# A change to a kernel

A Trainium2 kernel in raw Bass. Each change is traced through the code before it is run; then its result is given, and at the end why.

## The inputs

From the reference program:

~~~python
D_MODEL = 1024
BATCH = 1
SEQ = 256
DEPTH = 2
DEC_BATCH = 1
DEC_SEQ = 64
PAST_LEN = 512
CHUNK = 64
POOL_WINDOWS = (2, 4, 8, 16)
N_POOL_GROUPS = len(POOL_WINDOWS)
POOL_GW = D_MODEL // N_POOL_GROUPS
POOL_BUF = max(POOL_WINDOWS) - 1
WINDOW = 128
N_BACK = WINDOW // CHUNK
HEAD_DIM = 64
N_HEADS = D_MODEL // HEAD_DIM
N_KV_HEADS = 4
GROUP = N_HEADS // N_KV_HEADS
D_FF = 7 * D_MODEL // 2
N_EXPERTS = 8
TOP_K = 2
PLE_DIM = 256
EPS = 1e-6
N_A = DEPTH // 2
N_B = DEPTH - N_A
N_DENSE = (DEPTH + 1) // 2
N_MOE = DEPTH // 2
NEG = -1e30
kernel_name = 'yoco_pool_swa_sink_stream_step'
_drawn_inputs = setup_inputs
def setup_inputs(seed: int = 0) -> dict:
    key = jax.random.key(seed)
    ks = iter(jax.random.split(key, 40))
    f32 = jnp.float32
    def nrm(shape, scale=1.0):
        return jax.random.normal(next(ks), shape, f32) * scale
    kv_buf = _kv_buf_len()
    kvw = N_KV_HEADS * HEAD_DIM
    qw = N_HEADS * HEAD_DIM
    return {
        'x_prompt': nrm((BATCH, SEQ, D_MODEL)),
        'x_sample': nrm((DEC_BATCH, DEC_SEQ, D_MODEL)),
        'state_pool': nrm((N_A, DEC_BATCH, POOL_BUF, D_MODEL)),
        'cache_k': nrm((DEC_BATCH, kv_buf, N_KV_HEADS, HEAD_DIM)),
        'cache_v': nrm((DEC_BATCH, kv_buf, N_KV_HEADS, HEAD_DIM)),
        'p_prompt': nrm((DEPTH, BATCH, SEQ, PLE_DIM)),
        'p_sample': nrm((DEPTH, DEC_BATCH, DEC_SEQ, PLE_DIM)),
        'g_mix': 1.0 + nrm((DEPTH, D_MODEL), 0.05),
        'g_ffn': 1.0 + nrm((DEPTH, D_MODEL), 0.05),
        'g_ple': 1.0 + nrm((DEPTH, D_MODEL), 0.05),
        'g_kv': 1.0 + nrm((D_MODEL,), 0.05),
        'g_final': 1.0 + nrm((D_MODEL,), 0.05),
        'w_pool': nrm((N_A, N_POOL_GROUPS, POOL_GW, POOL_GW), POOL_GW ** -0.5),
        'pool_scale': 1.0 + nrm((N_A, D_MODEL), 0.1),
        'w_q': nrm((N_B, D_MODEL, qw), D_MODEL ** -0.5),
        'b_q': nrm((N_B, qw), 0.02),
        'w_k': nrm((D_MODEL, kvw), D_MODEL ** -0.5),
        'b_k': nrm((kvw,), 0.02),
        'w_v': nrm((D_MODEL, kvw), D_MODEL ** -0.5),
        'b_v': nrm((kvw,), 0.02),
        'w_o': nrm((N_B, qw, D_MODEL), qw ** -0.5),
        'sinks': nrm((N_B, N_HEADS), 0.5),
        'w1_dense': nrm((N_DENSE, D_MODEL, D_FF), D_MODEL ** -0.5),
        'w3_dense': nrm((N_DENSE, D_MODEL, D_FF), D_MODEL ** -0.5),
        'w2_dense': nrm((N_DENSE, D_FF, D_MODEL), D_FF ** -0.5),
        'w_router': nrm((N_MOE, D_MODEL, N_EXPERTS), D_MODEL ** -0.5),
        'b_router': nrm((N_MOE, N_EXPERTS), 0.01),
        'w1_moe': nrm((N_MOE, N_EXPERTS, D_MODEL, D_FF), D_MODEL ** -0.5),
        'w3_moe': nrm((N_MOE, N_EXPERTS, D_MODEL, D_FF), D_MODEL ** -0.5),
        'w2_moe': nrm((N_MOE, N_EXPERTS, D_FF, D_MODEL), D_FF ** -0.5),
        'w_ple_proj': nrm((DEPTH, PLE_DIM, D_MODEL), PLE_DIM ** -0.5),
        'w_ple_gate': nrm((DEPTH, D_MODEL, D_MODEL), D_MODEL ** -0.5),
    }
def setup_inputs(seed=0):
    import zlib
    import numpy as np
    out = dict(_drawn_inputs(seed))
    spreads = {}
    factors = {'g_ple': 2.957, 'b_q': 8.0, 'b_k': 3.053, 'sinks': 34.518, 'b_router': 4.858, 'b_v': 2.674}
    for name, (base, spread) in spreads.items():
        noise = np.random.default_rng([zlib.crc32(name.encode()), seed]).standard_normal(out[name].shape)
        drawn = base * np.exp(spread * noise) if base else spread * noise
        out[name] = __import__('jax').numpy.asarray(drawn.astype(out[name].dtype))
    for name, factor in factors.items():
        out[name] = (out[name] * factor).astype(out[name].dtype)
    return out
~~~

## The kernel

This version passes the check below. Parts that the changes do not touch are left out, as marked.

~~~python
import concourse.bass as bass
from concourse import mybir
from contextlib import ExitStack
F32 = mybir.dt.float32
F32R = mybir.dt.float32r
BF16 = mybir.dt.bfloat16
I32 = mybir.dt.int32
U32 = mybir.dt.uint32
ALU = mybir.AluOpType
ACT = mybir.ActivationFunctionType
AX = mybir.AxisListType
P = 128
D, TP, TS = 1024, 256, 64
T = TP + TS
KC = D // P
# ... lines 16 to 39 left out
SEQ = [("g", 0), ("u", 0)]
# ... lines 41 to 57 left out
def build(nc, A):
    ctx = ExitStack()
    with ctx:
# ... lines 61 to 64 left out
        PS = ctx.enter_context(nc.psum_tensor("PS", [P, 8, 512], F32))
        raw = sb("raw", [P, NRAW, UNIT])
        Sh, Sl = sb("Sh", [P, NSPL, UNIT], F32R), sb("Sl", [P, NSPL, UNIT], F32R)
        NA = 12 * T
        Ah, Al = sb("Ah", [P, NA], F32R), sb("Al", [P, NA], F32R)
# ... lines 70 to 110 left out
        y_dram = nc.dram_tensor("y_dram", (T + P, D), F32, kind="Internal").ap()
        rows_dram = nc.dram_tensor("rows_dram", (T, D), F32, kind="Internal").ap()
        cnt = sb("cnt", [1, 4])
        extra = sb("extra", [1, 1], I32)
        def view(t, a, n, k=None):
            v = t[:, a:a + n]
            return v if k is None else v.rearrange("p (k n) -> p k n", k=k)
        sq3 = view(sq, 0, KC * T, KC)
        Ah3, Al3 = view(Ah, 0, KC * T, KC), view(Al, 0, KC * T, KC)
        PA = (KC * T, 3072)
        xrows, hrows = view(G, 0, 3 * D, 3), view(G, 3 * D, 3 * D, 3)
        gB = view(G, 6 * D, D)
        steady, first = view(G, 7 * D, 4 * BAND, 4), view(G, 7 * D + 4 * BAND, 4 * BAND, 4)
        tail, head = view(G, 7 * D + 8 * BAND, 4 * TS, 4), view(G, 7 * D + 8 * BAND + 4 * TS, 16)
        ssq, std3, rs = view(st, 16, 3), view(st, 19, 3), view(st, 22, 3)
        sg, gmt = view(sq, 0, 2 * T, 2), view(sq, 2 * T, 2 * T, 2)
        rstd2 = rstd[:, None, :].broadcast_to([P, 2, T])
        def operand(a, s, c):
            return view(a, KC * T + T * c, T) if s == 3 and c < 3 else view(a, T * c, T)
        guT = view(G, 0, FC * T, FC)
        GUOFF = [2 * T * n for n in (5, 0, 1, 2, 5, 0, 2, 5)]
        sig, gtm, ep3s = view(G, 0, 2 * T, 2), view(G, 2 * T, 2 * T, 2), (view(G, 4 * T, KC * T, KC), sq3)
        xw, yrows = view(G, 4 * T, KC * T, KC), view(G, 12 * T, 3 * D, 3)
# ... lines 134 to 136 left out
        qT = view(G, 0, KC * T, KC)
        kTt = view(G, KC * T, 2 * NKEY, 2)
        vv = view(G, KC * T + 2 * NKEY, 1024, 4)
        pb0 = KC * T + 2 * NKEY + 1024
        pp = view(G, pb0, 4 * 384, 4)
        psm = view(G, pb0 + 4 * 384, 512, 2)
        vT = view(sq, 0, 2 * T, 2)
        pTr = view(sq, 0, 2048, 4)
        hrow = view(G, pb0, 3 * D, 3)
        xrow = view(G, FC * T - D, D)
        yrow = view(G, pb0 - 640, D)
        yback = view(G, FC * T - 4 * D, 3 * D, 3)
        sgm, gum = view(G, 0, 1024, 2), view(G, 1024, 1024, 2)
        yout = hT[:, :, :].rearrange("p k t -> p (k t)")[:, 0:1024]
        xgh, xgl = view(Ah, 0, KC * P, KC), view(Al, 0, KC * P, KC)
        gth, gtl = view(Ah, 1024, 1024, 8), view(Al, 1024, 1024, 8)
# ... lines 153 to 167 left out
        h_ready, hh_ready, hl_ready = sem("h_ready"), sem("hh_ready"), sem("hl_ready")
# ... lines 169 to 179 left out
        hrow_done, hrow_ready = sem("hrow_done"), sem("hrow_ready")
        ixs_ready, ixn_ready, empty_ready = sem("ixs_ready"), sem("ixn_ready"), sem("empty_ready")
        rows_stored, xrow_loaded, ix_ready, sn_ready, fetch_begun = sem("rows_stored"), sem("xrow_loaded"), sem("ix_ready"), sem("sn_ready"), sem("fetch_begun")
        msilu_done, gum_ready, t_done, th_ready, tl_ready = (sem(n) for n in ("msilu_done", "gum_ready", "t_done", "th_ready", "tl_ready"))
        P_ready, gath_done, xh_ready, xl_ready, slots_done, gs_ready = (sem(n) for n in (
            "P_ready", "gath_done", "xh_ready", "xl_ready", "slots_done", "gs_ready"))
# ... lines 186 to 193 left out
        def _(sp):
            def load(q, src, r=0):
                if q >= NRAW:
                    sp.wait_ge(lo_ready, r * NRAW + (q - NRAW + 1))
                if not isinstance(r, int):
                    sp.sem_inc(slots_freed, 1)
# ... lines 200 to 280 left out
        def _(pool):
# ... lines 282 to 300 left out
                                        pattern=[[1, BAND]], channel_multiplier=-1))
                if g == 0:
                    pool.wait_ge(inv_ready, 1)
                    pool.affine_select(out=head, in_=inv[:, :], compare_op=ALU.is_ge, fill=0.0, base=0,
                                       pattern=[[1, 16]], channel_multiplier=-1).then_inc(head_ready, 1)
            pool.iota(iota[:, :], pattern=[[1, T]], base=0, channel_multiplier=0,
                      allow_small_or_imprecise_dtypes=True).then_inc(consts, 1)
            pool.iota(slot[:, :], pattern=[[0, 1]], base=0, channel_multiplier=1,
                      allow_small_or_imprecise_dtypes=True).then_inc(consts, 1)
            pool.iota(tg[:, :, 0], pattern=[[0, 3]], base=0, channel_multiplier=1,
                      allow_small_or_imprecise_dtypes=True).then_inc(consts, 1)
            pool.iota(tg[:, :, 1], pattern=[[P, 3]], base=-T, channel_multiplier=0,
                      allow_small_or_imprecise_dtypes=True).then_inc(consts, 1)
            pool.wait_ge(consts, 4)
            pool.affine_select(out=tri[:, :], in_=ones[:, :], compare_op=ALU.is_gt, fill=0.0, base=0,
                               pattern=[[1, P]], channel_multiplier=-1).then_inc(consts, 1)
            pool.memset(rt[:, 2, 2:4], -1.0).then_inc(consts, 1)
            pool.memset(onesb[:, :], 1.0).then_inc(consts, 1)
            pool.wait_ge(consts, 11)
            pool.tensor_copy(trib[:, :], tri[:, :]).then_inc(consts, 1)
            pool.wait_ge(consts, 12)
            pool.memset(lg[:, :, :], 0.0).then_inc(consts, 1)
            pool.wait_ge(hrows_ready, 3)
            pool.dma_start(A["pool_prompt"], hrows[P - HIST:P, 1, :]).then_inc(pool_stored, 16)
            pool.dma_start(A["pool_sample"], hrows[TS - HIST:TS, 2, :]).then_inc(pool_stored, 16)
            pool.wait_ge(unit_done, Q_PROJ + 1)
            pool.memset(xrow, 0.0).then_inc(consts, 1)
            pool.wait_ge(consts, NCONST + 2)
            for t in range(4):
                r = TS if t == 2 else P
                a = P * t - (P - TS if t == 3 else 0)
                pool.dma_start(y_dram[a:a + r, :], xrow[0:r, :]).then_inc(y_summed, 16)
            def gather_rows(count):
                pool.wait_ge(ix_ready, count)
                pool.sem_inc(fetch_begun, 1)
                pool.indirect_dma_start(xrow, None, rows_dram, bass.IndirectOffsetOnAxis(ix[:, 0:1], 0)).then_inc(xrow_loaded, 16)
            pool.wait_ge(rs_ready, 1)
            pool.tensor_copy(tg[:, :, 5], rsc[:, :]).then_inc(rpart_ready, 1)
            pool.wait_ge(rpart_ready, 1)
            pool.tensor_tensor(rrest[:, :], rsc[:, :], tg[:, :, 5], ALU.subtract).then_inc(rpart_ready, 1)
            pool.wait_ge(rpart_ready, 2)
            pool.tensor_copy(tg[:, :, 6], rrest[:, :]).then_inc(rpart_ready, 1)
            pool.wait_ge(rpart_ready, 3)
            pool.tensor_tensor(tg[:, :, 7], rrest[:, :], tg[:, :, 6], ALU.subtract).then_inc(rpart_ready, 1)
            pool.wait_ge(rows_stored, 96)
            pool.wait_ge(y_summed, 64)
            gather_rows(1)
            pool.wait_ge(gate_ready, 1)
            pool.tensor_copy(gpart[:, :, :, 0], gate[:, :, :]).then_inc(gpart_ready, 1)
            pool.wait_ge(gpart_ready, 1)
            pool.tensor_tensor(grest[:, :, :], gate[:, :, :], gpart[:, :, :, 0], ALU.subtract).then_inc(gpart_ready, 1)
            pool.wait_ge(gpart_ready, 2)
            pool.tensor_copy(gpart[:, :, :, 1], grest[:, :, :]).then_inc(gpart_ready, 1)
            pool.wait_ge(gpart_ready, 3)
            pool.tensor_tensor(gpart[:, :, :, 2], grest[:, :, :], gpart[:, :, :, 1], ALU.subtract).then_inc(gpart_ready, 1)
            pool.wait_ge(routed, 1)
            m = pool.value_load(extra[0:1, 0:1], min_val=0, max_val=2)
            with pool.Fori(0, m * NE + (NE - 1)) as i:
                pool.wait_ge(gath_done, i * 2 + 2)
                gather_rows(i + 2)
                pool.wait_ge(ixs_ready, i + 1)
                pool.wait_ge(y_ready, i * 2 + 4)
                pool.sem_inc(fetch_begun, 1)
                pool.indirect_dma_start(y_dram, bass.IndirectOffsetOnAxis(ixs[:, 0:1], 0), yrow, None,
                                        compute_op=ALU.add).then_inc(y_summed, 16)
            end = m * (NE * RND) + (NE - 1) * RND
            q = Q_MOE + NU + 3
            pool.wait_ge(lo_ready, end * NRAW + q)
            for half in range(2):
# ... lines 370 to 375 left out
        def _(act):
            act.sem_inc(sq_ready, KC)
            act.sem_inc(std_ready, 1)
            act.sem_inc(silu_done, 2)
            act.sem_inc(y_ready, 2)
            def hi(q, r=0):
# ... lines 382 to 384 left out
                for o in (0, UNIT // 2):
                    nc.scalar.activation(Sh[:, q % NSPL, o:o + UNIT // 2], raw[:, q % NRAW, o:o + UNIT // 2], ACT.Copy).then_inc(hi_ready, 1)
# ... lines 387 to 401 left out
            def weighted(g, k, c0, c1):
                out = hT if k == 4 else xw
                for c in range(c0, c1):
                    act.wait_ge(x_ready, KC * (k - 1) + c + 1)
                    nc.scalar.activation(out[:, c, :], xT[:, c, :], ACT.Copy, scale=vec[:, g, c:c + 1]).then_inc(h_ready, 1)
            def high_g(s, g, k, c0=0, c1=KC):
                for c in range(c0, c1):
                    act.wait_ge(x_ready, KC * (k - 1) + (c | (k == 1)) + 1)
                    nc.scalar.activation(operand(Ah, s, c), xT[:, c, :], ACT.Copy, scale=vec[:, g, c:c + 1]).then_inc(hh_ready, 1)
# ... lines 411 to 419 left out
            for c in range(KC):
                act.wait_ge(band_done, c + 1)
                nc.scalar.activation(Ah3[:, c, :], PS[:, c, 0:T], ACT.Copy).then_inc(hh_ready, 1)
# ... lines 423 to 434 left out
            def high_gu(d, src):
                o = GUOFF[d]
                nc.scalar.activation(view(Ah, o, 2 * T), src, ACT.Copy).then_inc(gh_ready, 1)
# ... lines 438 to 465 left out
            nc.scalar.activation(view(Ah, PA[0], 2 * T), pT[:, :], ACT.Copy).then_inc(ph_ready, 1)
            def embedding(layer, q, n):
# ... lines 468 to 472 left out
                nc.scalar.activation(ep3s[layer][:, c, :], PS[:, EBANK[n] if layer else c, 0:T], ACT.Copy).then_inc(eple_ready, 1)
            def gate_phase(layer, k, s, g, q, r, ahead):
# ... lines 475 to 499 left out
                if layer:
# ... lines 501 to 504 left out
                    for t in range(3):
                        r = TS if t == 2 else P
                        act.wait_ge(hrow_done, 7 + t)
                        nc.scalar.activation(yrows[0:r, t, 0:512], PS[0:r, t, :], ACT.Copy, scale=rsc[0:r, t:t + 1]).then_inc(yfirst_ready, 1)
# ... lines 509 to 534 left out
            nc.scalar.activation(view(Ah, PA[1], 2 * T), pT[:, :], ACT.Copy).then_inc(ph_ready, 1)
# ... lines 536 to 555 left out
            def high_o(j):
                act.wait_ge(pv_done, j + 1)
                nc.scalar.activation(Ah3[:, j, :], PS[:, PVBANK[j % 2], 0:T], ACT.Copy).then_inc(oh_ready, 1)
# ... lines 559 to 565 left out
            for j in range(KC):
                if 1 <= j < KC - 1:
                    exps(j + 1)
                for n in range(2):
                    act.wait_ge(pT_done, 2 * j + n + 1)
                    nc.scalar.activation(pTr[:, 2 * (j % 2) + n, :], PS[:, 5 + n, :], ACT.Copy).then_inc(pT_ready, 1)
                if j:
                    high_o(j - 1)
            high_o(KC - 1)
            hi(Q_O + 2)
            table(ACT.Sqrt)
            hi(Q_O + 3)
            def row_copy(t, half):
                r, o = TS if t == 2 else P, 512 * half
                act.wait_ge(hrow_done, 3 * half + t + 1)
                nc.scalar.activation(hrow[0:r, t, o:o + 512], PS[0:r, RBANK[t], :], ACT.Copy).then_inc(hrow_ready, 1)
            for u in range(4):
                for c in (2 * u, 2 * u + 1):
                    squares(4, c, c + 1)
                    weighted(G_FFN1, 4, c, c + 1)
                    if c == 6:
                        for t in range(3):
                            row_copy(t, 0)
                if u < 2:
                    hi(Q_O + u + 4)
            act.wait_ge(part_logits, 1)
            nc.scalar.activation(std[:, :], PS[:, 7, 0:T], ACT.Copy).then_inc(part_moved, 1)
            row_copy(0, 1)
            root_columns(4)
            row_copy(1, 1)
            row_copy(2, 1)
            table(ACT.Exp)
            act.wait_ge(top_ready, 1)
            nc.scalar.activation(rt[:, :, 1], rt[:, :, 0], ACT.Exp).then_inc(gexp_ready, 1)
            table(ACT.Silu)
            def high_x(hf, count):
                act.wait_ge(gath_done, count)
                nc.scalar.activation(view(Ah, 512 * hf, 512), PS[:, 1 + 3 * hf, :], ACT.Copy).then_inc(xh_ready, 1)
            hi(Q_O + 6)
            for n in range(KC - 1):
                embedding(1, Q_EMB, n)
            high_x(0, 1)
            high_x(1, 2)
            embedding(1, Q_EMB, KC - 1)
            hi(Q_O + 7)
            act.wait_ge(routed, 1)
            m = act.value_load(extra[0:1, 0:1], min_val=0, max_val=2)
            def turn(at, last):
                def high_t(b):
                    act.wait_ge(t_done, at(NBK) + (b + 1))
                    nc.scalar.activation(view(Ah, 1024 + 512 * (b % 2), 512), PS[:, 0, :], ACT.Copy).then_inc(th_ready, 1)
                for n in range(NU):
                    kind, b = SEQ[n // 2]
                    if n % 2 and kind == "g":
                        if b == 0:
                            act.wait_ge(gs_ready, at(1) + 1)
                        act.wait_ge(unit_done, at(NU) + (Q_MOE + n + 1))
                        nc.scalar.activation(sgm[:, b % 2, :], PS[:, 2 + 2 * (b % 2), :], ACT.Silu, scale=gs[:, 1:2]).then_inc(msilu_done, 1)
                    if n % 2 == 0 and kind == "u" and b:
                        high_t(b - 1)
                    if n == NU - 4:
                        if not last:
                            high_x(0, at(2) + 3)
                            high_x(1, at(2) + 4)
                        high_t(NBK - 1)
                    if n == NU - 1:
                        if not last:
                            act.wait_ge(unit_done, at(NU) + (Q_MOE + NU))
                            act.wait_ge(y_summed, at(16) + 64)
                        for hf in range(2):
                            if last:
                                if hf:
                                    act.wait_ge(unit_done, at(NU) + (Q_MOE + NU))
                                else:
                                    act.wait_ge(yhalf_done, 1)
                                nc.scalar.activation(yout[:, 512 * hf:512 * hf + 512], PS[:, 6 + hf, :], ACT.Copy, scale=gs[:, 0:1]).then_inc(yh_ready, 1)
                            else:
                                nc.scalar.activation(yrow[:, 512 * hf:512 * hf + 512], PS[:, 6 + hf, :], ACT.Copy,
                                                     scale=gs[:, 0:1]).then_inc(y_ready, 1)
                    if not last or n < NU - 1:
                        hi(Q_MOE + n + NSPL, at(RND))
# ... lines 647 to 652 left out
        def _(pe):
# ... lines 654 to 683 left out
            pe.sem_inc(stat_done, 1)
# ... lines 685 to 723 left out
            def chunk_by_chunk(q, banks, s, left=None):
                w = [tuple(unit(q + n, KC)) for n in range(len(banks))]
                for k in range(KC):
                    pe.wait_ge(hl_ready, KC * s + k + 1)
                    for (wh, wl), bank in zip(w, banks):
                        for f in range(2):
                            last = mm3(PS[:, bank + f, 0:T], wh[:, k, P * f:P * f + P], wl[:, k, P * f:P * f + P], operand(Ah, s, k), operand(Al, s, k),
# ... lines 731 to 763 left out
            def down_unit(d, r=0):
# ... lines 765 to 767 left out
                gh, gl = view(Ah, o, 2 * T, 2), view(Al, o, 2 * T, 2)
# ... lines 769 to 780 left out
            def embed(layer, q, ns):
                wh, wl = unit(q, 2)
                pe.wait_ge(pl_ready, layer + 1)
                pAh, pAl = (view(x, PA[layer], 2 * T, 2) for x in (Ah, Al))
                for n in ns:
# ... lines 786 to 789 left out
                    elif n < 3:
                        pe.wait_ge(h_ready, KC)
# ... lines 792 to 798 left out
            def gate_phase(layer, k, s, q, r):
# ... lines 800 to 810 left out
                                           kk == 0, kk == KC - 1, skip_group_check=True)
                                if f == 0 and kk == KC - 1:
                                    done.then_inc(half_done, 1)
                        done.then_inc(unit_done, 1)
                        continue
                    for f in range(2):
                        c = 2 * u + f
                        if c == 2 + layer:
                            pe.wait_ge(eple_ready, KC * layer + order.index(7) + 1)
                            if layer:
                                norm(k)
                        if c == 7:
                            pe.wait_ge(std_ready, k + 1)
                        pe.wait_ge(eple_ready, KC * layer + order.index(c) + 1)
                        dense(PS[:, c, 0:T], wh, wl, f, Ah3, Al3, (hl_ready, KC * s),
                              k if c == 2 and not layer else None).then_inc(unit_done if f else half_done, 1)
                if layer:
                    def turned(t, c, bank):
                        r = TS if t == 2 else P
                        return nc.tensor.transpose(PS[0:r, bank, P * (c % 4):P * (c % 4) + P], xw[:, c, P * t:P * t + r], ident[:, :])
                    def columns(c, start):
                        for t in range(3):
                            r = TS if t == 2 else P
                            last = mm(PS[0:r, STATB[k + 1], t:t + 1], squared(k + 1)[:, c, P * t:P * t + r], ones[:, 0:1], start and t == 0, not start,
                                      skip_group_check=True)
                        return last
                    pe.wait_ge(h_ready, KC + 4)
                    for t in range(3):
                        for c in range(4):
                            last = turned(t, c, t)
                        last.then_inc(hrow_done, 1)
# ... lines 842 to 854 stand in the diff
            pe.wait_ge(gsc_ready, KC)
            norm(3)
            def scores(j):
                a, b0 = j // 4, 2 * (j % 2)
                def part(b, half, c0, cols, q0, keys):
                    o = 64 * b
                    return mm(PS[64 * half:64 * half + 64, b0 + b, c0:c0 + cols], qT[o:o + 64, j, q0:q0 + 64],
                              kTt[o:o + 64, a, keys:keys + cols], True, True, skip_group_check=True)
                def sample(b, half):
                    o = 64 * b
                    return mm(PS[o:o + 64, b0 + half, 384:480], qT[o:o + 64, j, TP:T],
                              kTt[o:o + 64, a, TP + 96 * half:TP + 96 * half + 96], True, True, skip_group_check=True)
                sample(0, 1)
                sample(1, 0).then_inc(crossed, 1)
                for b in range(2):
                    part(b, b, 64 * b, 192, P + 64 * b, 64 * b)
                for b in range(2):
                    part(b, b, 256, 64 + 64 * b, 64 * b, 0)
                for b in range(2):
                    sample(b, b)
                pe.wait_ge(crossed, j + 1)
                for b in range(2):
                    part(b, 1 - b, 64 - 64 * b, 192, 2 * P - 64 - 64 * b, 64 - 64 * b)
                for b in range(2):
                    last = part(b, 1 - b, 256, P - 64 * b, 64 - 64 * b, 0)
                last.then_inc(score_done, 1)
            for u in range(4):
                if u == 3:
                    pe.wait_ge(cache_loaded, 32)
                    pe.wait_ge(masked, 1)
                    scores(0)
# ... lines 886 to 958 left out
            def row_blocks(c):
                for t in range(3):
                    r, q = TS if t == 2 else P, c % 4
                    last = nc.tensor.transpose(PS[0:r, RBANK[t], P * q:P * q + P], hT[:, c, P * t:P * t + r], ident[:, :])
                    if q == 3:
                        last.then_inc(hrow_done, 1)
# ... lines 965 to 972 left out
            for u in range(1, 4):
# ... lines 974 to 976 left out
                for f in range(2):
                    dense(PS[:, 2 * (u % 2) + f, 0:T], wh, wl, f, Ah3, Al3, (ol_ready, 0)).then_inc(unit_done if f else half_done, 1)
                    if u == 3 and f == 0:
                        pe.wait_ge(h_ready, 4)
# ... lines 981 to 983 left out
            pe.wait_ge(h_ready, KC - 1)
# ... lines 985 to 989 left out
            pe.wait_ge(h_ready, KC)
# ... lines 991 to 1000 left out
                    w = trib if i == t else onesb
                    last = mm(PS[:, 1, 8 * t:8 * t + 8], w[:, :], sel[:, i, :], i == 0, i == min(t, 2))
            last.then_inc(pos_done, 1)
            def gather(count):
                pe.wait_ge(xrow_loaded, count * 16)
                for hf in range(2):
                    for c in range(4):
                        last = nc.tensor.transpose(PS[:, 1 + 3 * hf, P * c:P * c + P], xrow[:, 512 * hf + P * c:512 * hf + P * c + P], ident[:, :])
                    last.then_inc(gath_done, 1)
            def slot_info():
                for t in range(3):
                    last = mm(PS[:, 1, 0:8], Pm[:, t, :], tg[:, t, :], t == 0, t == 2)
                last.then_inc(slots_done, 1)
            embed(1, Q_EMB, range(2, 3))
            pe.wait_ge(number_ready, 1)
            for t in range(3):
                last = mm(PS[:, 1, 0:2], Pm[:, t, :], tg[:, t, 0:2], t == 0, t == 2)
            last.then_inc(number_done, 1)
            embed(1, Q_EMB, range(3, KC - 1))
            pe.wait_ge(rpart_ready, 4)
            pe.wait_ge(P_ready, 1)
            slot_info()
            pe.wait_ge(eple_ready, KC + 4)
            pe.wait_ge(sn_ready, 1)
            gather(1)
            embed(1, Q_EMB, range(KC - 1, KC))
            pe.wait_ge(routed, 1)
            m = pe.value_load(extra[0:1, 0:1], min_val=0, max_val=2)
            def turn(at, last):
                def up(kind, b, h):
                    n = POS[kind, b] + h
# ... lines 1032 to 1043 stand in the diff
                def transposes(b):
                    pe.wait_ge(gum_ready, at(NBK) + (b + 2))
                    pe.wait_ge(tl_ready, at(NBK) + (b + 1))
                    for q in range(4):
                        done = nc.tensor.transpose(PS[:, 0, P * q:P * q + P], gum[:, b % 2, P * q:P * q + P], ident[:, :])
                    done.then_inc(t_done, 1)
                def down(b, h):
                    if h == 0:
                        pe.wait_ge(tl_ready, at(NBK) + (b + 2))
                    if b == 0 and h == 0:
                        pe.wait_ge(y_ready, at(2) + 2)
                    wh, wl = unit(Q_MOE + POS["d", b] + h, 2, at(RND))
                    if last and b == NBK - 1 and h == 1:
                        for hf in range(2):
                            for f in range(2):
                                j = 4 * (b % 2) + 2 * h + f
                                done = mm3(PS[:, 6 + hf, :], gth[:, j, :], gtl[:, j, :], wh[:, f, 512 * hf:512 * hf + 512], wl[:, f, 512 * hf:512 * hf + 512],
                                           False, f == 1)
                            done.then_inc(unit_done if hf else yhalf_done, 1)
                        return
                    for f in range(2):
                        if POS["d", b] + h == NU - 4 and f == 1:
                            transposes(NBK - 1)
                        for hf in range(2):
                            j = 4 * (b % 2) + 2 * h + f
                            done = mm3(PS[:, 6 + hf, :], gth[:, j, :], gtl[:, j, :], wh[:, f, 512 * hf:512 * hf + 512], wl[:, f, 512 * hf:512 * hf + 512],
                                       b == 0 and h == 0 and f == 0, b == NBK - 1 and h == 1 and f == 1)
                    done.then_inc(unit_done, 1)
                def earlier(c):
                    if c == 0:
                        pe.wait_ge(y_back, 48)
# ... lines 1075 to 1080 left out
                for kind, b in SEQ:
                    if kind == "u" and b:
                        transposes(b - 1)
                    if POS[kind, b] == NU - 4 and not last:
                        gather(at(1) + 2)
                    for h in range(2):
                        n = POS[kind, b] + h
                        if n == NSLOT and not last:
                            pe.wait_ge(P_ready, at(1) + 2)
# ... lines 1090 to 1092 left out
                        if kind == "d":
                            down(b, h)
                        else:
                            up(kind, b, h)
# ... lines 1097 to 1109 left out
        def _(v):
# ... lines 1111 to 1122 left out
            def low(out, x, high, done):
                return nc.vector.tensor_tensor(out, x, high.bitcast(F32), ALU.subtract).then_inc(done, 1)
# ... lines 1125 to 1127 left out
            def low_g(s, g, c):
                v.wait_ge(hh_ready, KC * s + c + 1)
                nc.vector.scalar_tensor_tensor(out=operand(Al, s, c), in0=xT[:, c, :], scalar=vec[:, g, c:c + 1], in1=operand(Ah, s, c).bitcast(F32),
# ... lines 1131 to 1144 left out
            v.sem_inc(gu_ready, 2)
            v.sem_inc(tl_ready, 1)
            v.sem_inc(gum_ready, 1)
# ... lines 1148 to 1173 left out
            for c in range(KC):
                v.wait_ge(hh_ready, c + 1)
                low(Al3[:, c, :], PS[:, c, 0:T], Ah3[:, c, :], hl_ready)
# ... lines 1177 to 1213 left out
            def six_units(i, at, j0=0):
                for j in range(j0, 6):
                    if j % 2:
                        glu_dense(i, j // 2, at(j // 2))
# ... lines 1218 to 1222 left out
            six_units(0, j0=1, at=lambda b: view(G, 2 * T * b, 2 * T, 2))
            with v.Fori(1, 4) as i:
                six_units(i, lambda b: G[:, bass.ds(i * (6 * T) + 2 * T * b, 2 * T)].rearrange("p (k n) -> p k n", k=2))
            def low_gu(d, src):
                low(view(Al, GUOFF[d], 2 * T), src, view(Ah, GUOFF[d], 2 * T), gl_ready)
# ... lines 1228 to 1246 left out
            low(view(Al, PA[0], 2 * T), pT[:, :], view(Ah, PA[0], 2 * T), pl_ready)
# ... lines 1248 to 1252 left out
                nc.vector.tensor_tensor(xT[:, c, :], xT[:, c, :], PS[:, (c + 4) % 8, 0:T], ALU.add).then_inc(x_ready, 1)
                if c:
                    low_g(2, G_PLE0, c - 1)
            low_g(2, G_PLE0, KC - 1)
            def gate_phase(layer, k, s, g, q, r, ahead):
                if ahead:
                    lo(q + 2, r)
                tree(k)
                lo(q + 3, r)
                norm(k)
                def gate_normed(c):
                    if c % 2:
                        v.wait_ge(unit_done, r * NRAW + (q + 2 + c // 2))
                    else:
                        v.wait_ge(half_done, 12 * layer + c // 2 + 1)
                    nc.vector.tensor_tensor(sig[:, c % 2, :], PS[:, c, 0:T], rstd[:, :], ALU.mult).then_inc(gsc_ready, 1)
                def gated(d):
                    v.wait_ge(eple_ready, KC * layer + ORDS[layer].index(d) + 1)
                    v.wait_ge(sig_ready, KC * layer + d + 1)
                    link(nc.vector.tensor_tensor(gtm[:, d % 2, :], sig[:, d % 2, :], ep3s[layer][:, d, :], ALU.mult))
                    nc.vector.tensor_tensor(xT[:, d, :], xT[:, d, :], gtm[:, d % 2, :], ALU.add).then_inc(x_ready, 1)
                if layer:
                    gate_normed(0)
                    for c in range(1, 5):
                        gate_normed(c)
                        gated(c - 1)
                    gate_normed(5)
                    gated(4)
                    gated(5)
                    for c in (1, 2, 3):
                        added(k + 1, c)
                    gate_normed(6)
# ... lines 1285 to 1292 stand in the diff
                gate_normed(1)
                gated(0)
                gate_normed(2)
                gated(1)
                lo(q + 4, r)
                gate_normed(3)
                gated(2)
                gate_normed(4)
                gated(3)
                lo(q + 5, r)
                low_g(3, G_KV, 0)
                gate_normed(5)
                gated(4)
                low_g(3, G_KV, 1)
                gated(5)
                lo(q + 6, r)
                low_g(3, G_KV, 2)
                gate_normed(6)
                gated(6)
                gate_normed(7)
                gated(7)
            gate_phase(0, 2, 2, G_PLE0, Q_PROJ, 0, True)
            for c in range(3, KC):
                low_g(3, G_KV, c)
            tree(3)
            lo(Q_GATE + 6)
            for c in range(KC):
                low_g(4, G_MIX1, c)
            norm(3)
            lo(Q_K + 3)
            for a in range(2):
                nc.vector.tensor_tensor(hT[:, 2 * a:2 * a + 2, :], PS[:, 2 * a:2 * a + 2, 0:T], rstd2, ALU.mult).then_inc(kvs_ready, 1)
            def low_p1():
                v.wait_ge(ph_ready, 2)
                low(view(Al, PA[1], 2 * T), pT[:, :], view(Ah, PA[1], 2 * T), pl_ready)
# ... lines 1328 to 1371 left out
            def low_o(j):
                v.wait_ge(oh_ready, j + 1)
                low(Al3[:, j, :], PS[:, PVBANK[j % 2], 0:T], Ah3[:, j, :], ol_ready)
# ... lines 1375 to 1403 left out
            v.sem_inc(rs_ready, 1)
            v.wait_ge(consts, NCONST + 2)
            v.wait_ge(lg_done, 1)
            for t in range(3):
                r = TS if t == 2 else P
                last = nc.vector.scalar_tensor_tensor(out=lg[0:r, t, :], in0=PS[0:r, 7, NE * t:NE * t + NE], scalar=rsc[0:r, t:t + 1],
                                                      in1=br[0:r, :], op0=ALU.mult, op1=ALU.add)
            link(last)
            for t in range(3):
                last = nc.vector.max(top[:, t, :], lg[:, t, :])
            link(last)
            for t in range(3):
                last = nc.vector.max_index(topi[:, t, :], top[:, t, :], lg[:, t, :])
            link(last)
            nc.vector.tensor_tensor(rt[:, :, 0], top[:, :, 1], top[:, :, 0], ALU.subtract).then_inc(top_ready, 1)
            nc.vector.tensor_copy(rt[:, 0:2, 2:4], topi[:, 0:2, 0:2])
            link(nc.vector.tensor_copy(rt[0:TS, 2, 2:4], topi[0:TS, 2, 0:2]))
            numbers = iota[:, None, 0:NE].broadcast_to([P, 3, NE])
            def column(c):
                return rt[:, :, c:c + 1].broadcast_to([P, 3, NE])
            nc.vector.tensor_tensor(gate[:, :, :], numbers, column(2), ALU.is_equal)
            link(nc.vector.tensor_tensor(oh[:, :, :], numbers, column(3), ALU.is_equal))
            nc.vector.tensor_tensor(sel[:, :, :], gate[:, :, :], oh[:, :, :], ALU.add).then_inc(sel_ready, 1)
            v.wait_ge(pos_done, 1)
            nc.vector.scalar_tensor_tensor(out=posm[:, :, :], in0=PS[:, 1, 0:24].rearrange("p (t e) -> p t e", t=3), scalar=1.0,
                                           in1=sel[:, :, :], op0=ALU.add, op1=ALU.mult).then_inc(stepped, 1)
            most = nc.vector.reduce_max(cnt[0:1, 0:1], PS[0:1, 1, 24:32], AX.X)
            def one_hots(e, steps):
                v.wait_ge(stepped, steps)
                for t in range(3):
                    nc.vector.tensor_scalar(Pm[:, t, :], iota[:, 1:P + 1], posm[:, t, bass.ds(e, 1)], None, ALU.is_equal)
                nc.vector.tensor_copy(tg[:, :, 2:5], gpart[:, :, bass.ds(e, 1), :]).then_inc(P_ready, 1)
                v.wait_ge(P_ready, steps)
# ... lines 1437 to 1443 stand in the diff
                nc.vector.reduce_sum(sn[:, 1:3], PS[:, 1, 2:8].rearrange("p (a b) -> p a b", a=2), AX.X).then_inc(sn_ready, 1)
                v.wait_ge(sn_ready, count)
                nc.vector.tensor_scalar(ix[:, :], sn[:, 0:1], float(T), float(T - 1), ALU.add, ALU.min).then_inc(ix_ready, 1)
            def place_slots(count):
                nc.vector.scalar_tensor_tensor(out=empty[:, :], in0=sn[:, 0:1], scalar=0.0, in1=slot[:, :],
                                               op0=ALU.is_ge, op1=ALU.mult).then_inc(empty_ready, 1)
                v.wait_ge(empty_ready, count)
                nc.vector.scalar_tensor_tensor(out=ixn[:, :], in0=sn[:, 0:1], scalar=float(T), in1=empty[:, :],
                                               op0=ALU.add, op1=ALU.add).then_inc(ixn_ready, 1)
            def use_gates(count):
                nc.vector.tensor_copy(gs[:, :], sn[:, 1:3]).then_inc(gs_ready, 1)
            v.wait_ge(stepped, 1)
            for t in range(3):
                last = nc.vector.tensor_scalar(Pm[:, t, :], iota[:, 1:P + 1], posm[:, t, 0:1], None, ALU.is_equal)
            last.then_inc(number_ready, 1)
            link(most)
            v.wait_ge(number_done, 1)
            nc.vector.reduce_sum(sn[:, 0:1], PS[:, 1, 0:2], AX.X).then_inc(number_taken, 1)
            v.wait_ge(number_taken, 1)
            nc.vector.tensor_scalar(ix[:, :], sn[:, 0:1], float(T), float(T - 1), ALU.add, ALU.min).then_inc(ix_ready, 1)
            v.wait_ge(gexp_ready, 1)
            link(nc.vector.tensor_scalar(rt[:, :, 0], rt[:, :, 1], 1.0, None, ALU.add))
            link(nc.vector.reciprocal(rt[:, :, 0], rt[:, :, 0]))
            link(nc.vector.tensor_tensor(rt[:, :, 0], rt[:, :, 0], rsc[:, :], ALU.mult))
            link(nc.vector.tensor_tensor(rt[:, :, 1], rt[:, :, 1], rt[:, :, 0], ALU.mult))
            nc.vector.tensor_tensor(gate[:, :, :], gate[:, :, :], column(0), ALU.mult)
            link(nc.vector.tensor_tensor(oh[:, :, :], oh[:, :, :], column(1), ALU.mult))
            nc.vector.tensor_tensor(gate[:, :, :], gate[:, :, :], oh[:, :, :], ALU.add).then_inc(gate_ready, 1)
            nc.vector.tensor_scalar(cnt[0:1, 1:2], cnt[0:1, 0:1], float(P), None, ALU.is_gt)
            link(nc.vector.tensor_scalar(cnt[0:1, 2:3], cnt[0:1, 0:1], float(2 * P), None, ALU.is_gt))
            link(nc.vector.tensor_tensor(cnt[0:1, 3:4], cnt[0:1, 1:2], cnt[0:1, 2:3], ALU.add))
            nc.vector.tensor_copy(extra[0:1, 0:1], cnt[0:1, 3:4]).then_inc(routed, 1)
            v.wait_ge(gpart_ready, 4)
            nc.vector.tensor_copy(tg[:, :, 2:5], gpart[:, :, 0:1, :]).then_inc(P_ready, 1)
            v.wait_ge(P_ready, 1)
            nc.vector.tensor_scalar(posm[:, :, 0:1], posm[:, :, 0:1], float(-P), None, ALU.add).then_inc(stepped, 1)
            v.wait_ge(slots_done, 1)
# ... lines 1481 to 1490 stand in the diff
            def turn(at, last, following=None):
                def low_t(b):
                    v.wait_ge(th_ready, at(NBK) + (b + 1))
                    o = 1024 + 512 * (b % 2)
                    low(view(Al, o, 512), PS[:, 0, :], view(Ah, o, 512), tl_ready)
                for n in range(NU):
                    kind, b = SEQ[n // 2]
                    if n % 2 and kind == "u":
                        v.wait_ge(msilu_done, at(NBK) + (b + 1))
                        v.wait_ge(unit_done, at(NU) + (Q_MOE + n + 1))
                        nc.vector.tensor_tensor(gum[:, b % 2, :], sgm[:, b % 2, :], PS[:, 3 + 2 * (b % 2), :], ALU.mult).then_inc(gum_ready, 1)
                    if n % 2 == 0 and kind == "u" and b:
                        low_t(b - 1)
                    if last:
                        if n == 0:
                            nc.vector.tensor_scalar(PT[:, :], iota[:, :], -float(T), sn[:, 0:1], ALU.add, ALU.is_equal).then_inc(PT_ready, 1)
                        if n % 2 == 0 and 0 <= n - NBACK < 2 * KC:
                            c = (n - NBACK) // 2
                            v.wait_ge(yT_done, c + 1)
                            nc.vector.tensor_tensor(xT[:, c, :], xT[:, c, :], PS[:, 1, 0:T], ALU.add).then_inc(y_added, 1)
                    else:
                        if n == NU // 2:
                            one_hots(following, at(1) + 2)
                        if n == NSLOT - 1:
                            v.wait_ge(ixn_ready, at(1) + 1)
                            v.wait_ge(y_summed, at(16) + 64)
                            nc.vector.tensor_copy(ixs[:, :], ixn[:, :]).then_inc(ixs_ready, 1)
                        if n == NSLOT + 1:
                            take_slots(at(1) + 2)
                        if n == NSLOT + 2:
                            place_slots(at(1) + 2)
                    if n == NU - 4:
                        if not last:
                            low_x(0, at(2) + 3)
                            low_x(1, at(2) + 4)
                        low_t(NBK - 1)
                    if n == NU - 1 and not last:
                        v.wait_ge(y_ready, at(2) + 4)
                        use_gates(at(1) + 2)
                    if not last or n < NU - 1:
                        lo(Q_MOE + n + NSPL, at(RND))
# ... lines 1532 to 1546 left out
            v.sem_inc(rs_ready, 1)
            for t in range(3):
                r = TS if t == 2 else P
                v.wait_ge(hrow_done, 10 + t)
                nc.vector.tensor_scalar(yrows[0:r, t, 512:D], PS[0:r, 3 + t, :], rsc[0:r, t:t + 1], None, ALU.mult).then_inc(ysecond_ready, 1)
def kernel(**inputs):
# ... lines 1553 to 1579 left out
    for n in range(NU):
        kind, b = SEQ[n // 2]
        h = n % 2
        if kind == "d":
            o = 512 * b + 256 * h
            moe[:, n] = rows(a["w2_moe"][0][:, o:o + 256].reshape(NE * 256, D), NE)
        else:
            w = a["w1_moe" if kind == "g" else "w3_moe"][0][:, 512 * h:512 * h + 512, 512 * b:512 * b + 512]
# ... lines 1588 to 1611 left out
    for name, x in ins.items():
        arrays["in_" + name] = np.ascontiguousarray(x)
        A[name] = nc.dram_tensor("in_" + name, x.shape, mybir.dt.from_np(x.dtype), kind="ExternalInput").ap()
    for name, shape in outs.items():
        A[name] = nc.dram_tensor("out_" + name, shape, F32, kind="ExternalOutput").ap()
# ... lines 1617 to 1625 left out
~~~

## The check

Each version is built for the chip and then run in the instruction-level simulator with its race detector on. The run must end, and the outputs must be finite and agree with the reference within bounds. A version can fail by a data race, a semaphore race, a deadlock, NaN or inf, wrong values, a read of memory that it has not written, or a refusal by the build. The simulator fills memory that was never written with NaN and refuses most reads of bytes that still belong to an earlier tile.

## Change 1, to the kernel above

~~~diff
--- before.py
+++ after.py
@@ -842,13 +842,15 @@
                     pe.wait_ge(gsc_ready, KC * 2 - 1)
                     pe.wait_ge(sum_ready, k + 1)
                     columns(0, True)
+                    pe.wait_ge(h_ready, KC + 7)
+                    for t in range(3):
+                        for c in range(4, 7):
+                            turned(t, c, 3 + t)
                     pe.wait_ge(sq_ready, KC * (k + 2))
                     columns(KC - 1, False).then_inc(stat_done, 1)
                     pe.wait_ge(h_ready, KC + 8)
                     for t in range(3):
-                        for c in range(4, KC):
-                            last = turned(t, c, 3 + t)
-                        last.then_inc(hrow_done, 1)
+                        turned(t, KC - 1, 3 + t).then_inc(hrow_done, 1)
             gate_phase(0, 2, 2, Q_PROJ, 0)
             pe.wait_ge(gsc_ready, 4)
             chunk_by_chunk(Q_K, (0, 2), 3, kv_left)
@@ -1032,12 +1034,12 @@
                     bank = 2 + 2 * (b % 2) + (kind == "u")
                     if kind == "u" and b == 0:
                         pe.wait_ge(eple_ready, 2 * KC)
-                    if kind == "g" and b == 0:
-                        pe.wait_ge(xl_ready, at(2) + (h + 1))
                     if kind == "g" and b != 1 and h == 0:
                         pe.wait_ge(gum_ready, at(NBK) + (b + 1 if b == 0 else b))
                     wh, wl = unit(Q_MOE + n, 4, at(RND))
                     for k in range(4):
+                        if kind == "g" and b == 0 and k % 2 == 0:
+                            pe.wait_ge(xl_ready, at(4) + (2 * h + k // 2 + 1))
                         done = mm3(PS[:, bank, :], xgh[:, 4 * h + k, :], xgl[:, 4 * h + k, :], wh[:, k, :], wl[:, k, :],
                                    h == 0 and k == 0, h == 1 and k == 3)
                     done.then_inc(unit_done, 1)
@@ -1285,8 +1287,8 @@
                     added(k + 1, 4)
                     gated(6)
                     added(k + 1, 5)
+                    gate_normed(7)
                     added(k + 1, 6)
-                    gate_normed(7)
                     gated(7)
                     return
                 gate_normed(0)
@@ -1437,7 +1439,8 @@
                 nc.vector.tensor_scalar(posm[:, :, bass.ds(e, 1)], posm[:, :, bass.ds(e, 1)], float(-P), None, ALU.add).then_inc(stepped, 1)
             def low_x(hf, count):
                 v.wait_ge(xh_ready, count)
-                low(view(Al, 512 * hf, 512), PS[:, 1 + 3 * hf, :], view(Ah, 512 * hf, 512), xl_ready)
+                for o in (0, 256):
+                    low(view(Al, 512 * hf + o, 256), PS[:, 1 + 3 * hf, o:o + 256], view(Ah, 512 * hf + o, 256), xl_ready)
             def take_slots(count):
                 v.wait_ge(slots_done, count)
                 nc.vector.reduce_sum(sn[:, 0:1], PS[:, 1, 0:2], AX.X)
@@ -1481,10 +1484,10 @@
             nc.vector.reduce_sum(sn[:, 1:3], PS[:, 1, 2:8].rearrange("p (a b) -> p a b", a=2), AX.X).then_inc(sn_ready, 1)
             v.wait_ge(sn_ready, 1)
             lo(Q_O + 6)
+            low_x(0, 1)
+            low_x(1, 2)
             place_slots(1)
             use_gates(1)
-            low_x(0, 1)
-            low_x(1, 2)
             lo(Q_O + 7)
             v.wait_ge(routed, 1)
             m = v.value_load(extra[0:1, 0:1], min_val=0, max_val=2)
~~~

### Trace

1. The hunks, in order.
- H1 (TensorE, layer-1 gate phase): the transposes `turned(t, c, 3 + t)` for c = 4..6 move ahead of `pe.wait_ge(sq_ready, KC * (k + 2))`, behind a new `pe.wait_ge(h_ready, KC + 7)`. Column 7 stays behind `h_ready >= KC + 8` and carries `hrow_done`. Touches `xw`, PSUM banks 3, 4, 5.
- H2 (TensorE, `up`): the `xl_ready` wait moves inside the k loop, counted in fours, after the `gum_ready` wait and `unit(...)`.
- H3 (VectorE, layer 1): `gate_normed(7)` and `added(k + 1, 6)` swap. Touches bank 7, `sig[:, 1, :]`, `gsc_ready`.
- H4 (VectorE, `low_x`): one 512-wide subtract becomes two of 256, each incrementing `xl_ready`. Touches banks 1 and 4, `Ah`/`Al` 0..1023.
- H5 (VectorE): `low_x(0, 1)`, `low_x(1, 2)` move ahead of `place_slots(1)` and `use_gates(1)`.

2. H1, read of `xw`. Is `xw[:, 4:7, :]` written at `h_ready >= 15`? ScalarE's `weighted` increments `h_ready` once per column. The call with k = 4 writes `hT` and supplies counts 1..8, matching `pe.wait_ge(h_ready, KC)`. The later call writes `xw`, so column c gives count 9 + c. The unchanged `KC + 4` = 12 covers columns 0..3, and `KC + 8` = 16 covers column 7. Count 15 therefore covers columns 0..6, with one producing engine. The read is guarded.

3. H1, banks 3..5 against earlier readers. In layer 1 `dense(PS[:, c, 0:T], ...)` fills bank c and `gate_normed(c)` reads it, incrementing `gsc_ready`. Layer 0 supplies 8, so `gate_normed(c)` in layer 1 gives 9 + c. The moved transposes still follow `pe.wait_ge(gsc_ready, KC * 2 - 1)` = 15, which covers c = 0..6. Banks 3, 4, 5 are free. The embedding readers of `EBANK` finished earlier, since the c loop waits on `eple_ready` for every c. `columns` writes `STATB[k + 1]`; its value is left out. The unchanged order already had transposes after `columns`. The new order puts them between `columns(0, True)` and `columns(KC - 1, False)`.

4. That interleaving raises a question: do the transposes clear the written-bits of an open accumulation? `columns(0, True)` starts the group in `PS[0:r, STATB[k + 1], t:t + 1]` and `columns(7, False)` adds onto it. The Trainium skill, PSUM — Partial Sum Buffer, states that a `first_mm` write clears the bits of the whole bank on the quadrants written, and that a later matmul without it then overwrites. So the sum breaks only if `STATB[k + 1]` is 3, 4 or 5. The printed lines exclude this. In the passing code, all of banks 3..5 (columns 0..511, including 0..2) are overwritten by transposes after only `h_ready >= 16`, with no wait on any reader of the statistic. Banks 0..2 hold rows until ScalarE copies them after `rsc` exists. Bank 7 is still read by `gate_normed(7)` when `gsc_ready` is 15. Bank 6 is the one that `gsc_ready >= 15` frees, which explains that wait. The statistic sits outside 3..5.

5. H1, completion signal. Bank 3 + t now gets columns 4..6 early and column 7 late, with the increment on the late one. The Trainium skill, TensorE: Matmul & The Clock Gate, says matmuls start and end in program order, and a transpose is a matmul. So `hrow_done` = 10, 11, 12 still implies whole banks, and `v.wait_ge(hrow_done, 10 + t)` keeps its count. Each transpose writes its own 128 columns and nothing accumulates, so clearing bits leaves the earlier data in place.

6. H1, deadlock. `h_ready >= 15` needs `x_ready` for column 6 from `gated(6)`, and ScalarE reaching `weighted` column 6. The ScalarE order is left out. TensorE next waits for `sq_ready` of column 7, which needs `gated(7)`, later than `gated(6)`. A cycle would need ScalarE to hold column 6 behind `stat_done` from `columns(7, False)`. The passing code waits for `h_ready >= 16` with no dependence printed that way. No printed line forms a cycle.

7. H3. `gate_normed(7)` waits `unit_done`, reads bank 7 and writes `sig[:, 1, :]`. The previous user of that half is column 5, consumed by `gated(5)` well before. Does the earlier position deadlock? Its producer, `dense` for c = 7, waits on `std_ready` and `eple_ready`, neither fed by `added(k + 1, 6)`. TensorE's `pe.wait_ge(sum_ready, k + 1)` comes only after the dense loop. The `gsc_ready` order is unchanged. The body of `added` is left out. Its neighbours change: it now follows `gate_normed(7)` instead of `added(k + 1, 5)`, and precedes `gated(7)`, which writes `gtm[:, 1, :]` and `xT[:, 7, :]` after waiting on `sig_ready`. The chain of `added` calls keeps its order and gains one instruction in between. No shared operand is visible.

8. H4 with H2, counts. Each `low_x` pair gives 4 increments: the prologue gives 1..4, turn i gives 4i + 5..4i + 8. `at(n)` scales with the turn index, as `at(2)` and `at(16)` show; its definition is left out. Turn 0: h = 0, k = 0 waits 1; k = 2 waits 2; h = 1, k = 0 waits 3; k = 2 waits 4. `xgl[:, j, :]` is `Al[128j : 128j + 128]`. Count 1 covers `Al` 0..255 (j = 0, 1), count 2 covers 256..511, count 3 covers j = 4, 5, count 4 covers j = 6, 7. With j = 4h + k these match. Turn 3 waits 13..16, which turn 2 produces. The last turn i = 7 (m = 0) waits 29..32, from turn 6's 29..32. `xgh` was written before `xh_ready`, which `low_x` waits on. VectorE alone increments, in queue order.

9. H2, what the old wait also guarded. Before, h = 0 implied bank 1 was read in full and h = 1 bank 4. The g, b = 0 matmuls write bank 2 only. The first write to bank 4 is g, b = 1, after the wait for count 4 has passed on TensorE. Bank 1 is next written by `slot_info` or `earlier`, later still. The wait now sits after `unit(...)` but before the first `mm3`, so nothing is issued unguarded. Operands remain one PSUM input plus SBUF, 256 fp32 at aligned offsets.

10. H5. `low_x(0, 1)` waits `xh_ready >= 1`. ScalarE's `high_x(0, 1)` needs `gath_done`, and `gather(1)` needs `sn_ready >= 1`, `eple_ready` and `xrow_loaded`, whose `ix_ready` was posted earlier. None needs `empty_ready`, `ixn_ready` or `gs_ready`. ScalarE waits on `gs_ready` only inside `turn`, after both `high_x`. No cycle. `place_slots` reads `sn[:, 0:1]` and `use_gates` reads `sn[:, 1:3]`, both still behind `v.wait_ge(sn_ready, 1)`. `high_x(1, 2)` reads bank 4 while `low_x(0, 1)` reads bank 1, so no collision. Overwrites of `Al` 0..1023 follow ScalarE's `high_x`, which follows TensorE's gather, after all earlier `Al3` matmuls.

11. Weighing. No printed line yields a fault. The riskiest new access is the early transpose into banks 3..5 inside the open statistic group; `pe.wait_ge(gsc_ready, KC * 2 - 1)` and `pe.wait_ge(h_ready, KC + 7)` close it, with the bank argument of step 4. Residual doubt lies in the omitted `added` and ScalarE order. The forecast is a pass.

Verdict before the run: it passes the check (chance of passing: 85 in 100).

### Result

The version passed the check.

## Why change 1 passed

A near version failed with a data race:

~~~text
PsumBankConflict: PSUM bank conflict (core 0): DVE READ(PS) and the earlier Activation READ(PS) both use PSUM bank 1, partitions 0-31, and nothing orders them: the earlier instruction is Activation instruction #372 and engine DVE is only synchronized with Activation instructions through #371.
Prior Instruction I-1884 : ACT Activation out=[dt.float32r@s_Ah_set+256:[[3840, 128], [1, 256]]] in=[dt.float32@PS_set+768:[[4096, 128], [1, 256]], 0, 1, 0] func=ActivationFunctionType.Copy  update:S[xh_ready]++1
[cut]
~~~

From that version to this one:

~~~diff
--- before.py
+++ after.py
@@ -333,4 +333,5 @@
             def gather_rows(count):
                 pool.wait_ge(ix_ready, count)
+                pool.sem_inc(fetch_begun, 1)
                 pool.indirect_dma_start(xrow, None, rows_dram, bass.IndirectOffsetOnAxis(ix[:, 0:1], 0)).then_inc(xrow_loaded, 16)
             pool.wait_ge(rs_ready, 1)
@@ -600,6 +601,5 @@
             def high_x(hf, count):
                 act.wait_ge(gath_done, count)
-                for o in (0, 256):
-                    nc.scalar.activation(view(Ah, 512 * hf + o, 256), PS[:, 1 + 3 * hf, o:o + 256], ACT.Copy).then_inc(xh_ready, 1)
+                nc.scalar.activation(view(Ah, 512 * hf, 512), PS[:, 1 + 3 * hf, :], ACT.Copy).then_inc(xh_ready, 1)
             hi(Q_O + 6)
             for n in range(KC - 1):
@@ -1288,6 +1288,6 @@
                     gated(6)
                     added(k + 1, 5)
+                    gate_normed(7)
                     added(k + 1, 6)
-                    gate_normed(7)
                     gated(7)
                     return
@@ -1439,6 +1439,6 @@
                 nc.vector.tensor_scalar(posm[:, :, bass.ds(e, 1)], posm[:, :, bass.ds(e, 1)], float(-P), None, ALU.add).then_inc(stepped, 1)
             def low_x(hf, count):
+                v.wait_ge(xh_ready, count)
                 for o in (0, 256):
-                    v.wait_ge(xh_ready, 2 * count - 1 + o // 256)
                     low(view(Al, 512 * hf + o, 256), PS[:, 1 + 3 * hf, o:o + 256], view(Ah, 512 * hf + o, 256), xl_ready)
             def take_slots(count):
~~~

The tightest place is `low_x`, which now reads each gathered PSUM bank in two halves, `PS[:, 1 + 3 * hf, o:o + 256]`, while ScalarE's `high_x` reads the same bank. The rule comes from the Trainium skill, PSUM — Partial Sum Buffer: two engines on one bank × quadrant at once collide, reads against reads included, even on disjoint columns.

Here `high_x` copies all 512 columns in one activation with one `xh_ready` increment. `low_x` opens with `v.wait_ge(xh_ready, count)`, so ScalarE has left the bank before either subtract starts.

The near version split `high_x` into two copies and waited `2 * count - 1 + o // 256`. For hf = 0, count = 1, o = 0 that is 1, met by the first copy alone. The message names the second copy, I-1884: it writes `s_Ah_set+256` and reads `PS_set+768`, which is 512 + 256, the upper half of bank 1. It is Activation #372, while VectorE is synchronized only through #371. The VectorE instruction is not printed; it is likely the o = 0 subtract on columns 0..255. The other two hunks, the `fetch_begun` increment and the swap of `gate_normed(7)` (bank 7) with `added(k + 1, 6)`, show no access to bank 1 in the printed lines. The message and the skill page agree, and on a chip the page reports an error status and wrong reads (not run).

The finer `xl_ready` counts are safe because each covers the part of `xgh` and `xgl` that TensorE reads next from SBUF, and TensorE writes banks 4 and 1 again only after its wait for count 4 (steps 8 and 9).

The trace in hindsight. Step 8 decided it: four increments per pair, waits 1..4, and `xgh` covered through the `xh_ready` wait. Step 10 compared ScalarE with VectorE only across banks 4 and 1. The trace never set `high_x` against `low_x` on the same bank, the near version's fault, and ranked the transposes riskiest.

Step 4 is false at "after only `h_ready >= 16`": those transposes also follow `gsc_ready >= 15`, `sum_ready` and `sq_ready`. It is also false at "The printed lines exclude this": `STATB` is left out, so bank 6 is a guess.

Steps 2 (the `weighted` call that writes `xw`), 3 (`EBANK`, `order`), 6 (ScalarE order), 7 (`added`) and 8 (`at`) rested on left-out lines. The pass settles those doubts for the simulator only.

To carry over. When a PSUM evacuation shared by ScalarE and VectorE is split into column pieces, check that the second engine's wait covers every access of the first engine to that bank × quadrant, not only the matching columns. Finer counts toward a consumer that reads SBUF need a recount and a check of what the coarser wait also guarded, as in step 9.
